# A change to a kernel

A Trainium2 kernel in raw Bass. Each change is traced through the code before it is run; then its result is given, and at the end why.

## The inputs

From the reference program:

~~~python
D_MODEL = 1024
BATCH = 1
SEQ = 1024
DEPTH = 2
DEC_BATCH = 8
DEC_SEQ = 4
PAST_LEN = 2048
PAGE_SIZE = 128
N_MIXERS = 4
GROUP_W = D_MODEL // N_MIXERS
HEAD_DIM = 64
N_HEADS = GROUP_W // HEAD_DIM
CONV_W = 3
DIL_PAIRS = ((128, 1), (512, 4), (2048, 16))
DIL_BLOCK = 128
MAX_WINDOW = 2048
DSA_TOPK = 256
DSA_QBLOCK = 128
IDX_HEADS = 4
IDX_DIM = 32
CHUNK = 128
GMLP_GROUPS = 4
ROPE_THETA = 500000.0
ROPE_FRAC = 4
D_FF = -(-8 * D_MODEL // (3 * 256)) * 256
EPS = 1e-6
SPLIT_SIZES = (GROUP_W,) * 9 + (IDX_HEADS * IDX_DIM, IDX_DIM, IDX_HEADS) + (GROUP_W,) * 2
PROJ_COLS = sum(SPLIT_SIZES)
ATTN_SCALE = HEAD_DIM ** -0.5
kernel_name = "hymba_conv_dilated_dsa_gmlp_step"
_drawn_inputs = setup_inputs
def setup_inputs(seed: int = 0) -> dict:
    key = jax.random.key(seed)
    ks = jax.random.split(key, 24)
    n_pages = PAST_LEN // PAGE_SIZE
    n_pool = (5 * DEC_BATCH * n_pages) // 4
    wb = min(MAX_WINDOW, PAST_LEN)
    def nrm(k, shape, s=1.0):
        return s * jax.random.normal(k, shape, jnp.float32)
    perm = jax.random.permutation(ks[8], n_pool)
    page_table = perm[:DEC_BATCH * n_pages].reshape(DEC_BATCH, n_pages).astype(jnp.int32)
    return {
        "x_prompt": nrm(ks[0], (BATCH, SEQ, D_MODEL)),
        "x_sample": nrm(ks[1], (DEC_BATCH, DEC_SEQ, D_MODEL)),
        "cache_conv_a": nrm(ks[2], (DEPTH, DEC_BATCH, CONV_W - 1, GROUP_W)),
        "cache_k_b": nrm(ks[3], (DEPTH, DEC_BATCH, wb, N_HEADS, HEAD_DIM)),
        "cache_v_b": nrm(ks[4], (DEPTH, DEC_BATCH, wb, N_HEADS, HEAD_DIM)),
        "cache_k_c": nrm(ks[5], (DEPTH, n_pool, PAGE_SIZE, N_HEADS, HEAD_DIM)),
        "cache_v_c": nrm(ks[6], (DEPTH, n_pool, PAGE_SIZE, N_HEADS, HEAD_DIM)),
        "cache_kidx_c": nrm(ks[7], (DEPTH, n_pool, PAGE_SIZE, IDX_DIM)),
        "page_table": page_table,
        "w_in": nrm(ks[9], (DEPTH, D_MODEL, PROJ_COLS), D_MODEL ** -0.5),
        "conv_w_a": nrm(ks[10], (DEPTH, CONV_W, GROUP_W), 0.5),
        "ln_g_d": 1.0 + nrm(ks[11], (DEPTH, GROUP_W), 0.05),
        "ln_b_d": nrm(ks[12], (DEPTH, GROUP_W), 0.02),
        "w_s_d": nrm(ks[13], (DEPTH, GMLP_GROUPS, CHUNK, CHUNK), CHUNK ** -0.5),
        "b_s_d": 1.0 + nrm(ks[14], (DEPTH, GMLP_GROUPS, CHUNK), 0.1),
        "w_o": nrm(ks[15], (DEPTH, D_MODEL, D_MODEL), D_MODEL ** -0.5),
        "w_gate": nrm(ks[16], (DEPTH, D_MODEL, D_FF), D_MODEL ** -0.5),
        "w_up": nrm(ks[17], (DEPTH, D_MODEL, D_FF), D_MODEL ** -0.5),
        "w_down": nrm(ks[18], (DEPTH, D_FF, D_MODEL), D_FF ** -0.5),
        "g_pre_mix": 1.0 + nrm(ks[19], (DEPTH, D_MODEL), 0.05),
        "g_post_mix": 1.0 + nrm(ks[20], (DEPTH, D_MODEL), 0.05),
        "g_pre_ffn": 1.0 + nrm(ks[21], (DEPTH, D_MODEL), 0.05),
        "g_post_ffn": 1.0 + nrm(ks[22], (DEPTH, D_MODEL), 0.05),
    }
def setup_inputs(seed=0):
    import zlib
    import numpy as np
    out = dict(_drawn_inputs(seed))
    spreads = {}
    factors = {'ln_b_d': 2.872}
    for name, (base, spread) in spreads.items():
        noise = np.random.default_rng([zlib.crc32(name.encode()), seed]).standard_normal(out[name].shape)
        drawn = base * np.exp(spread * noise) if base else spread * noise
        out[name] = __import__('jax').numpy.asarray(drawn.astype(out[name].dtype))
    for name, factor in factors.items():
        out[name] = (out[name] * factor).astype(out[name].dtype)
    return out
~~~

## The kernel

This version passes the check below. Parts that the changes do not touch are left out, as marked.

~~~python
from contextlib import ExitStack, contextmanager
import numpy as np
import concourse.bass as bass
from concourse import mybir
ALU = mybir.AluOpType
ACT = mybir.ActivationFunctionType
AX = mybir.AxisListType
F32 = mybir.dt.float32
BF16 = mybir.dt.bfloat16
I32 = mybir.dt.int32
F32R = mybir.dt.float32r
P = 128
D = 1024
DEPTH = 2
SEQ = 1024
DB, DT = 8, 4
PAST = 2048
PAGE = 128
PAGES = PAST // PAGE
POOL_PAGES = 5 * DB * PAGES // 4
# ... lines 21 to 32 left out
KC = D // P
FC = FF // P
NS = DB * DT
TILES = SEQ // P + 1
PT = SEQ // P
T = SEQ + NS
TH = T // 3
NBANK = 8
C_AH, C_AB, C_AC, C_BQ, C_BK, C_BV, C_CQ, C_CK, C_CV = (i * GW for i in range(9))
C_IX = 9 * GW
IXW = IXH * IXD + IXD + IXH
C_DU = C_IX + IXW
C_DV = C_DU + GW
PROJ = C_DV + GW
FAR_TILES = (PAST - 512) // 16 * DT // P
NEAR_TILES = 512 // P
BT = FAR_TILES + NEAR_TILES
CT = PAGES
BLOCKS = [[(C_IX, IXW)], [(C_CV, GW)], [(C_CQ, GW)], [(C_CK, GW)], [(C_DV, GW)], [(C_AH, P), (C_AC, P)], [(C_AH + P, P), (C_AC + P, P)],
          [(C_BQ, GW)], [(C_BK, GW)], [(C_BV, GW)], [(C_AB, GW)], [(C_DU, GW)]]
KIN = PAST // 512 * DB * P
PAGES_AT = 170720
EARLY_END = PAGES_AT + 4 * (KIN + 2 * KC * GW + P + NS + P + NS + 4 * len(SLOTS))
# ... lines 56 to 61 stand in the diff
    return slice(n * P, n * P + tok(n))
def log_count(gap):
    m = np.zeros(gap.shape, np.float32)
    for window, dil in ((128, 1), (512, 4), (2048, 16)):
        m += (gap >= 0) & (gap <= window) & (gap % dil == 0)
    return np.where(m > 0, np.log(np.maximum(m, 1)), NEG).astype(np.float32)
def constants():
    i = np.arange(P)
    out = {}
    out["ident"] = np.eye(P, dtype=np.float32)
    out["bias_b"] = log_count(SEQ - P + i[:, None] - np.arange(SEQ)[None, :]) / np.float32(SCALE)
    out["causal"] = np.where(i[None, :] <= i[:, None], 0, NEG).astype(np.float32)
    out["tril_t"] = (i[:, None] <= i[None, :]).astype(np.float32)
    r = np.arange(NS)
    b, t = r // DT, r % DT
    row = np.arange(P)
    hb, hh, ht = row // 32 + 4 * (row // 16 % 2), row // DT % NH, row % DT
    far = np.arange(FAR_TILES * P)
    far = far // DT * 16 + far % DT
# ... lines 81 to 104 left out
    pos = np.zeros((TILES, P), np.float32)
# ... lines 106 to 119 left out
def program(nc, io):
    nc.disable_value_cache = True
    with ExitStack() as es:
# ... lines 123 to 142 left out
        c.ps = es.enter_context(nc.psum_tensor("ps", [P, NBANK, 512], F32))
# ... lines 144 to 147 left out
        c.rope_h = sb("rope_h", [P, TILES, HD // 2])
        c.rope_i = sb("rope_i", [P, TILES, IXD // 2])
        c.page_rows, c.rows_next = sb("page_rows", [P, DB * PAGES // 4], I32), sb("rows_next", [P, DB * PAGES // 4], I32)
# ... lines 151 to 171 left out
def load_x(c, st):
    nc, io, ps, xT, hT = c.nc, c.io, c.ps, c.xT, c.hT
    PIECES = ((0, 3), (3, 6), (6, TILES))
    at = lambda p_: slice(PIECES[p_][0] * P, min(PIECES[p_][1] * P, T))
    wide = lambda p_: at(p_).stop - at(p_).start
    xt = nc.alloc_sbuf_tensor_at("x_tok", [P, TILES, D], F32, offset=c.m_at)
# ... lines 178 to 180 left out
    page_step, places, tables = sb("page_step", [P, 1]), sb("places", [1, DB * PAGES]), sb("tables", [1, DB * PAGES], I32)
# ... lines 182 to 184 left out
    x_in = [s(f"in{n}") for n in range(TILES)]
# ... lines 186 to 189 left out
    with nc.Block() as block:
        @block.sync
        def _(sp):
            sp.dma_start(tables[:, :], io["page_table"].rearrange("b p -> (b p)").rearrange("(o n) -> o n", o=1)).then_inc(table_in, 16)
            sp.dma_start(page_step[:, :], io["page_step"]).then_inc(table_in, 16)
            sp.dma_start(c.ident[:, :], io["ident"]).then_inc(ident_in, 16)
            for n in range(TILES):
                src = io["x_prompt"][0, n * P:n * P + P, :] if n < PT else io["x_sample"].rearrange("b t d -> (b t) d")
                sp.dma_start(xt[:tok(n), n, :], src).then_inc(x_in[n], 16)
            sp.dma_start(g, gain(io["g_pre_mix"], 0)).then_inc(g_in, 16)
            load_columns(c, sp, 0, 0)
            load_columns(c, sp, 1, 0)
            load_index_constants(c, sp)
            sp.dma_start(c.rope_h[:, :, :], io["rope_h"].rearrange("p (n w) -> p n w", n=TILES)).then_inc(rope_in, 16)
            sp.dma_start(c.rope_i[:, :, :], io["rope_i"].rearrange("p (n w) -> p n w", n=TILES)).then_inc(rope_in, 16)
            for p_, (_, end) in enumerate(PIECES):
                sp.wait_ge(kept_1, end)
                sp.wait_ge(kept_2, end)
                sp.dma_start(c.xpark.rearrange("p (k t) -> p k t", k=KC)[:, :, at(p_)], xT[:, :, at(p_)]).then_inc(c.x_parked if p_ < 2 else c.x_last_parked, 16)
            sp.wait_ge(g_in, 16)
            sp.wait_ge(rope_in, 32)
        @block.gpsimd
        def _(pool):
# ... lines 213 to 219 stand in the diff
            def turn(*tiles):
                for n in tiles:
                    m = tok(n)
                    pe.wait_ge(x_in[n], 16)
                    for half in range(2):
                        i = 2 * n + half
                        if i >= NB_TURN:
                            j = i - NB_TURN
                            pe.wait_ge(kept_2 if j % 2 else kept_1, j // 2 + 1)
                        for q in range(4):
                            k = 4 * half + q
                            ins = pe.transpose(ps[:, i % NB_TURN, q * P:q * P + m], xt[:m, n, k * P:(k + 1) * P], c.ident[:m, :m])
                        ins.then_inc(turned, 1)
            def total(p_):
                if p_:
                    pe.wait_ge(rooted, p_)
                for k in range(KC):
                    pe.wait_ge(squared, KC * p_ + k + 1)
# ... lines 238 to 240 left out
            pe.matmul(ps[:, 7, 0:DB * PAGES], c.ones[0:1, :], places[:, :], start=True, stop=True).then_inc(spread, 1)
# ... lines 242 to 248 left out
        def _(act):
# ... lines 250 to 253 left out
            def keep(*tiles):
                for n in tiles:
# ... lines 256 to 281 left out
        def _(dve):
            def keep(*tiles):
                for n in tiles:
# ... lines 285 to 298 left out
            for q in range(4):
                rows = slice(32 * q, 32 * q + 32)
                dve.tensor_scalar(c.page_rows[rows, :], ps[rows, 7, 0:DB * PAGES].rearrange("p (e q) -> p e q", q=4)[:, :, q],
                                  float(PAGE // 4), page_step[rows, 0:1], ALU.mult, ALU.add).then_inc(rows_set, 1)
            dve.wait_ge(rows_set, 4)
            dve.tensor_scalar(c.rows_next[:, :], c.page_rows[:, :], (DEPTH - 1) * POOL_PAGES * PAGE // 4, None, ALU.add)
# ... lines 305 to 309 left out
def mixer_buffers(c, st):
# ... lines 311 to 316 left out
    c.v = {"b": sb("v_b", [P, TILES, GW]), "c": sb("v_c", [P, TILES, GW])}
    c.chunk = {"b": 2, "c": 4}
    c.wi = sb("wi", [P, TILES, IXH])
    c.mask_c = sb("mask_c", [P, P * PT * (PT + 1) // 2], BF16)
    c.mask_s = sb("mask_s", [NS, PAST + NS], BF16)
    c.vn = sb("vn", [P, TILES, GW])
# ... lines 323 to 326 left out
def early_buffers(c, sem):
# ... lines 328 to 339 left out
    c.ki_sem, c.const_in = [sem(f"ki_in{ch}") for ch in range(PAST // 512)], sem("ix_const_in")
# ... lines 341 to 357 left out
def gather_index_page(c, pool, i, rows):
    page_keys = c.io["cache_kidx_c"].rearrange("l g (j c) d -> (l g j) (c d)", c=4)
    ch, b = i // DB, i % DB
    e = b * (PAST // 512) + ch
    pool.indirect_dma_start(c.ki_in[:, ch, b, :], None, page_keys,
                            bass.IndirectOffsetOnAxis(ap=rows[:, e:e + 1], axis=0)).then_inc(c.ki_sem[ch], 16)
def mask_at(n):
    return slice(P * n * (n + 1) // 2, P * (n + 1) * (n + 2) // 2)
def mix_in(c, st):
    nc, io, ps, hT, l = c.nc, c.io, c.ps, c.hT, c.l
# ... lines 368 to 375 left out
    st6, mv, ln_r = sb("ln_stats", [P, TILES, 6]), sb("ln_mv", [P, TILES, 2]), sb("ln_r", [P, TILES])
# ... lines 377 to 381 left out
    w_cols = sb("wi_col", [P, 1])
    late_v, late_e = c.vn[:, :, :].rearrange("p n t -> p (n t)"), c.ext_p[:, :, :].rearrange("p k t -> p (k t)")
    relu = late_v[:, 0:2048].rearrange("p (h t) -> p h t", h=IXH)
    ixz = late_v[:, 0:1024].rearrange("p (b t) -> p b t", b=DB)
# ... lines 386 to 389 left out
    ki_t = late_e[:, 0:1024].rearrange("p (b t) -> p b t", b=DB)
# ... lines 391 to 417 left out
    proj_done, freed_act, freed_dve = s("proj_done"), s("proj_freed_act"), s("proj_freed_dve")
    rope_1, rope_2, roped = s("rope_1"), s("rope_2"), s("roped")
    tp_done, tp_freed = s("tp_done"), s("tp_freed")
    staged_out = [s(f"staged_out{i}") for i in range(NSTAGE)]
    v_out = s("v_out")
    mv_set, mv_done, ln_rooted, ln_inv, ln_1, ln_2, ln_done, stats_done = (
        s(f"ln_{n}") for n in ("set", "mv", "rooted", "inv", "1", "2", "done", "stats_done"))
    heads_done, relud, relu_used = s("ix_heads"), s("ix_relu"), s("ix_relu_used")
    names = ("zeroed", "qi4", "ixq_turned", "ixf", "ixz", "w_col", "ki_turned", "ki_copied", "s_heads", "s_relu", "s_sum",
             "s_kept", "step", "cand", "counted", "ended", "unsigned", "sel", "united", "mask")
    q = {n: s(f"ix_{n}") for n in names}
    buf_turned, buf_set, ws_turned, ws_masked, w4_made, w4_masked, gated, gate_kept = (
        s(f"side_{n}") for n in ("buf_turned", "buf_set", "ws_turned", "ws_masked", "w4_made", "w4_masked", "gated", "gate_kept"))
    tap, state_set, state_turned, state_copied, state_out = (s(f"conv_{n}") for n in ("tap", "state_set", "state_turned", "state_copied", "state_out"))
    blocks = BLOCKS
    IX, CV, CQ, CK, DV, A0, A1, BQ, BK, BV, AB, DU = range(len(blocks))
    ROWS = (IX, CV, CQ, CK, DV, BQ, BK, BV)
    loads, at_w = [], [0, 0]
# ... lines 436 to 443 stand in the diff
    first = {g: min(i for i, u in enumerate(units) if u[0] == g) for g in range(len(blocks))}
    block_end = [max(i for i, u in enumerate(units) if u[0] == g) + 1 for g in range(len(blocks))]
    roping = [i for i, (g, n, _) in enumerate(units) if g in (IX, CQ, CK, BQ, BK)]
    rope_at = {i: r for r, i in enumerate(roping)}
    NTP = len(roping)
    TURN_LAG = 4
# ... lines 450 to 458 stand in the diff
    jobs = [("step", j) for j in range(BITS)] + [("end", 0)] + [("mask", j) for j in range(len(MASKED))]
    cost = {"step": lambda j: 5000, "end": lambda j: 8000, "mask": lambda j: 500 + 4.6 * (NKS if MASKED[j] == "s" else (MASKED[j] + 1) * P)}
    ends = [sum(cost[kind](j) for kind, j in jobs[:x + 1]) for x in range(len(jobs))]
    due, done_by = -10000, {}
    for i in range(SPREAD_AT, NU):
        due += ((3500 if units[i][1] < PT else 1500) - (900 if i in rope_at else 0)) if units[i][0] in ROWS else 4300
        done_by[i] = sum(e <= due for e in ends)
    left = slice(NEXT_LEFT if l else FIRST_LEFT, T)
    wide = left.stop - left.start
    assert T0 * P <= FIRST_LEFT and T0 * P <= NEXT_LEFT
    NORM_AT = T0 - 1
    g_y, g_x, rstd_y, rstd_x = c.gains[:, 2, :], c.gains[:, 3, :], c.rstd_y[:, 0:wide], c.rstd_x[:, 0:wide]
    left_inv, left_scaled, left_x, left_sq, left_sum, left_root, left_inv_x, left_h = (
        s(f"left_{n}") for n in ("inv", "scaled", "x", "sq", "sum", "root", "inv_x", "h"))
    bank = [i % 2 if i < SPREAD_AT else (0, 1, 5, 6, 7)[(i - SPREAD_AT) % 5] for i in range(NU)]
    turn_bank = [2 if i + TURN_LAG < SPREAD_AT or r % 2 else 4 for r, i in enumerate(roping)]
    turned_before = [max((x for x in range(r) if turn_bank[x] == turn_bank[r]), default=None) for r in range(NTP)]
# ... lines 476 to 482 stand in the diff
        return sum(units[roping[x]][0] in (IX, CK, BK) for x in range(r) if x % NSTAGE == e)
    def kv_rows(name, n):
        if n < PT:
            return io["p_" + name][l][0].rearrange("s h d -> s (h d)")[n * P:(n + 1) * P]
        return io["s_" + name][l].rearrange("b t h d -> (b t) (h d)")
    def kidx_rows(n):
        return io["p_kidx_c"][l][0][n * P:(n + 1) * P] if n < PT else io["s_kidx_c"][l].rearrange("b t d -> (b t) d")
    with nc.Block() as block:
        @block.sync
        def _(sp):
            sp.dma_start(late_e[:, 1024:2048], io["own_col"]).then_inc(in_, 16)
            if l:
                sp.wait_ge(left_x, KC)
                sp.dma_start(c.xpark.rearrange("p (k t) -> p k t", k=KC)[:, :, left], c.xT[:, :, left]).then_inc(c.x_last_parked, 16)
            nv = 0
            for i, (g, n, _) in enumerate(units):
                m = tok(n)
                if g in (CV, BV):
                    wait_freed(sp, i)
                    sp.dma_start(kv_rows("v_c" if g == CV else "v_b", n), c.v["c" if g == CV else "b"][:m, n, :]).then_inc(v_out, 16)
                    nv += 1
                if i in rope_at:
                    r = rope_at[i]
                    sp.wait_ge(roped, r + 1)
                    if g == IX:
                        sp.dma_start(kidx_rows(n), stage[:m, r % NSTAGE, 4 * IXD:5 * IXD]).then_inc(staged_out[r % NSTAGE], 16)
                    elif g in (CK, BK):
# ... lines 510 to 513 left out
                if i == SPREAD_AT:
                    sp.wait_ge(q["ki_turned"], HC)
# ... lines 516 to 526 left out
                    sp.dma_start(own_step, io["own_step"]).then_inc(late_in, 16)
                if i == first[BV]:
                    sp.wait_ge(ln_done, TILES)
                    sp.dma_start(io["s_v_d"][l].rearrange("b t n -> (b t) n"), c.vn[:NS, PT, :]).then_inc(v_out, 16)
                    nv += 1
                    sp.wait_ge(state_copied, 1)
                    sp.dma_start(io["p_conv_a"][l].rearrange("b i n -> (b i) n"), state_t[0:2, :]).then_inc(state_out, 16)
                    sp.dma_start(io["s_conv_a"][l].rearrange("b i n -> (b i) n"), state_t[2:NST, :]).then_inc(state_out, 16)
            sp.wait_ge(v_out, 16 * nv)
            sp.wait_ge(state_out, 32)
            for ch in range(HC):
                sp.wait_ge(ki_sem[ch], 16 * DB)
            for e in range(NSTAGE):
                sp.wait_ge(staged_out[e], 16 * staged(NTP, e))
        @block.tensor
        def _(pe):
            def project(i):
                g, n, th = units[i]
                if i == 0 or units[i - 1][0] != g:
# ... lines 546 to 552 stand in the diff
                    if n == parts_at(g):
                        for k in range(KC):
                            pe.matmul(ps[k % 4 * NS:k % 4 * NS + NS, bank[i], GW:GW + w], hT[:, k, cols(PT)], W[:, g % 2, k, 0:w],
                                            start=(k < 4), stop=(k >= 4), skip_group_check=True)
                    if n == PT:
                        pe.wait_ge(in_, NCONST)
                        pe.wait_ge(part_kept, ROWS.index(g) + 1)
                        pe.matmul(ps[:m, bank[i], 0:w], sum_heads[:, :], part[:, 0:w], start=True, stop=True).then_inc(proj_done, 1)
                        return
                    for k in range(KC):
                        ins = pe.matmul(ps[:m, bank[i], 0:w], hT[:, k, cols(n)], W[:, g % 2, k, 0:w], start=(k == 0), stop=(k == KC - 1))
                else:
                    for k in range(KC):
                        ins = pe.matmul(ps[:, bank[i], 0:TH], W[:, g % 2, k, n * P:(n + 1) * P], hT[:, k, th * TH:(th + 1) * TH],
                                        start=(k == 0), stop=(k == KC - 1))
                ins.then_inc(proj_done, 1)
            def turn(r):
                g, n, _ = units[roping[r]]
                m = tok(n)
# ... lines 572 to 574 left out
                if g == IX:
# ... lines 576 to 578 left out
                for e, src in enumerate(srcs):
                    a = e * P
                    ins = pe.transpose(ps[:, turn_bank[r], a:a + m], src, c.ident[:m, :m])
                ins.then_inc(tp_done, 1)
            def index_heads(k):
                n, a, w = chunks[k]
                pe.wait_ge(tp_freed, n + 1)
                if k:
                    pe.wait_ge(relud, IXH * k)
                for h in range(IXH):
                    ins = pe.matmul(ps[:, 4 + h, 0:w], c.qiT[32 * h:32 * h + 32, cols(n)], c.kiT[32 * h:32 * h + 32, a:a + w], start=True, stop=True)
                ins.then_inc(heads_done, 1)
            def turn_queries():
                pe.wait_ge(q["qi4"], 1)
                for h in range(IXH):
                    ins = pe.transpose(ps[:, 3, h * NS:(h + 1) * NS], qi4[:, h, :, :].rearrange("p r d -> p (r d)"), c.ident[:NS, :NS])
                pe.wait_ge(in_, NCONST)
                pe.matmul(ps[:, 3, P:P + IXH], rep_heads[:, :], c.wi[:NS, PT, :], start=True, stop=True).then_inc(q["ixq_turned"], 1)
# ... lines 597 to 604 stand in the diff
                    ins = pe.transpose(ps[:, 4 + b // 2, a:a + P], c.ki_in[:, ch, b, :], c.ident[:, :])
                ins.then_inc(q["ki_turned"], 1)
# ... lines 607 to 616 stand in the diff
                if ch:
                    pe.wait_ge(q["s_kept"], ch)
                w = 512 if ch < HC else NS
                pe.matmul(ps[:NS, 3, 0:w], sum_heads[:, :], R[:, 0:w], start=True, stop=True).then_inc(q["s_sum"], 1)
            def new_heads():
                pe.wait_ge(q["s_relu"], HC)
                pe.matmul(ps[:, 4, 0:NS], ixf[0:32, :], c.kiT[0:32, SEQ:T], start=True, stop=True).then_inc(q["s_heads"], 1)
            def turn_const(k):
                if k == 0:
                    pe.wait_ge(late_in, NLATE)
                    for e in range(2):
                        ins = pe.transpose(ps[:, 3, e * 16:e * 16 + 16], buf[:, e * P:(e + 1) * P], c.ident[:16, :16])
                    ins.then_inc(buf_turned, 1)
                elif k == 1:
                    pe.wait_ge(buf_set, 1)
                    for g in range(4):
                        ins = pe.transpose(ps[:, 3, g * P:(g + 1) * P], ws[:, g, :], c.ident[:, :])
                    ins.then_inc(ws_turned, 1)
# ... lines 635 to 637 left out
            def gate(x):
# ... lines 639 to 643 left out
                tiles = range(2 * x, min(2 * x + 2, TILES))
                for k in range(2):
                    if tiles[0] < PT:
# ... lines 647 to 650 left out
                    pe.matmul(out, of_half, bias, start=(k == 0), stop=False, skip_group_check=True)
                for j, n in enumerate(tiles):
                    m = tok(n)
                    pe.wait_ge(ln_done, n + 1)
                    for g in range(4):
                        out = ps[64 * (g % 2):64 * (g % 2) + 64, 3, g // 2 * 2 * P + j * P:g // 2 * 2 * P + j * P + m]
                        ins = pe.matmul(out, c.vn[:m, n, g * 64:(g + 1) * 64], wT[:, g, :] if n < PT else w4[:, g, :],
                                        start=False, stop=True, skip_group_check=True)
                ins.then_inc(gated, 1)
            def turn_state():
                pe.wait_ge(w4_masked, 4)
                pe.wait_ge(state_set, 3)
                for k in range(2):
                    ins = pe.transpose(ps[:NST, 3, k * P:(k + 1) * P], state[:, k, :], c.ident[:, :])
                ins.then_inc(state_turned, 1)
            for i in range(NU):
                if i - TURN_LAG in rope_at:
                    turn(rope_at[i - TURN_LAG])
                project(i)
                if i == NORM_AT:
                    for k in range(KC):
                        pe.wait_ge(left_sq, k + 1)
                        ins = pe.matmul(ps[:, 7, 0:wide], c.ones[:, :], hT[:, k, left], start=(k == 0), stop=(k == KC - 1))
                    ins.then_inc(left_sum, 1)
                if CHUNK_AT <= i < SAMPLE_AT:
                    index_heads(i - CHUNK_AT)
# ... lines 677 to 692 stand in the diff
                if i == TAP_AT + 2:
                    turn_state()
                if 0 <= i - GATE_AT < NGATE:
                    gate(i - GATE_AT)
        @block.scalar
        def _(act):
            def unload(i):
                g, n, th = units[i]
                act.wait_ge(proj_done, i + 1)
                if g in ROWS:
                    m = tok(n)
                    if n == parts_at(g):
                        w = sum(x for _, x in blocks[g])
                        act.activation(part[:, 0:w], ps[:, bank[i], GW:GW + w], ACT.Copy).then_inc(part_kept, 1)
                    src = ps[:m, bank[i], :]
                    if i in rope_at:
                        r = rope_at[i]
                        if r >= NSTAGE:
# ... lines 711 to 713 left out
                        w = IXW if g == IX else GW
                        dst = stage[:m, r % NSTAGE, 0:w]
                    else:
                        w = GW
                        dst = c.vn[:m, n, :] if g == DV else c.v["c" if g == CV else "b"][:m, n, :]
# ... lines 719 to 744 left out
            def copy_pages(ch):
                act.wait_ge(q["ki_turned"], ch + 1)
                if ch:
                    act.wait_ge(q["s_heads"], ch)
                act.activation(ki_t[:, :, :].rearrange("p (r e) t -> p r (e t)", r=4), ps[:, 4:8, 0:2 * P], ACT.Copy).then_inc(q["ki_copied"], 1)
# ... lines 750 to 754 left out
            def unturn(r):
                g, n, _ = units[roping[r]]
# ... lines 757 to 760 left out
            def keep_gate(x):
                act.wait_ge(gated, x + 1)
                m = 2 * P if 2 * x + 1 < TILES else NS
                act.activation(c.mT[:, 6:8, 2 * x * P:2 * x * P + m], ps[:, 3, :].rearrange("p (k t) -> p k t", k=2)[:, :, 0:m],
                               ACT.Copy).then_inc(gate_kept, 1)
            def background(kind, j):
                if kind == "step":
                    count_step(j)
                elif kind == "end":
# ... lines 770 to 772 left out
                elif j:
                    make_mask(j - 1)
            def make_mask(j):
                x = MASKED[j]
                act.wait_ge(q["united"], j + 1)
                if x == "s":
                    act.activation(junk[x][:, 0:PAST].rearrange("p (h t n) -> p h t n", h=HC, t=4),
                                   score[x][:, 0:PAST].rearrange("p (h n t) -> p h t n", h=HC, t=4), ACT.Copy, bias=NEG, scale=-NEG)
                    act.activation(junk[x][:, PAST:], score[x][:, PAST:], ACT.Copy, bias=NEG, scale=-NEG).then_inc(q["mask"], 1)
                    return
                act.activation(junk[x], score[x], ACT.Copy, bias=NEG, scale=-NEG).then_inc(q["mask"], 1)
            done = 0
            for i in range(NU):
                if i - TURN_LAG in rope_at and units[i - TURN_LAG][0] != IX:
                    unturn(rope_at[i - TURN_LAG])
                if not of_dve[i]:
                    unload(i)
                if i < 3:
                    square_left(*((0, 1, 2), (3, 4), (5, 6, 7))[i])
                if i == NORM_AT:
                    root_left()
# ... lines 794 to 801 stand in the diff
                if 0 <= i - GATE_AT < NGATE:
                    keep_gate(i - GATE_AT)
                while done < done_by.get(i, 0):
                    background(*jobs[done])
                    done += 1
            while done < len(jobs):
                background(*jobs[done])
                done += 1
# ... lines 810 to 815 stand in the diff
                m = tok(n)
                pool.tensor_scalar(c.vn[:m, n, :], c.vn[:m, n, :], mv[:m, n, 0:1], ln_r[:m, n:n + 1],
                                   ALU.subtract, ALU.mult).then_inc(ln_1, 1)
            for n in range(TILES):
                m = tok(n)
                pool.wait_ge(ln_1, n + 1)
                pool.tensor_tensor(c.vn[:m, n, :], c.vn[:m, n, :], ln_g[:m], ALU.mult).then_inc(ln_2, 1)
            for n in range(TILES):
                m = tok(n)
                pool.wait_ge(ln_2, n + 1)
                pool.tensor_tensor(c.vn[:m, n, :], c.vn[:m, n, :], ln_b[:m], ALU.add).then_inc(ln_done, 1)
            for j, x in enumerate(MASKED):
                pool.wait_ge(q["sel"], j + 1)
                pool.tensor_tensor(score[x], score[x], junk[x], ALU.add).then_inc(q["united"], 1)
            for ch in range(HC):
                pool.wait_ge(ki_sem[ch], 16 * DB)
            pool.dma_reset(range(ki_sem[0].num, ki_sem[-1].num + 1))
        @block.vector
        def _(dve):
# ... lines 835 to 840 left out
            def rotate(i):
                g, n, _ = units[i]
                r = rope_at[i]
                m, e = tok(n), rope_at[i] % NSTAGE
                H, w, tab = (5, IXD, c.rope_i) if g == IX else (4, HD, c.rope_h)
# ... lines 846 to 859 left out
                if g == IX:
# ... lines 861 to 869 left out
            def unload(r):
                g, n, _ = units[roping[r]]
# ... lines 872 to 875 left out
                if n == T0:
# ... lines 877 to 885 left out
                        dve.tensor_scalar(I[:, a:a + w], relu[:, h, 0:w], c.wi[:, n, 0:1], None, ALU.mult).then_inc(relu_used, 1)
                    else:
                        dve.wait_ge(relu_used, IXH * k + h)
                        dve.scalar_tensor_tensor(out=I[:, a:a + w], in0=relu[:, h, 0:w], scalar=c.wi[:, n, h:h + 1],
                                                 in1=I[:, a:a + w], op0=ALU.mult, op1=ALU.add).then_inc(relu_used, 1)
                if a + w == (n + 1) * P:
                    dve.wait_ge(relu_used, IXH * (k + 1))
                    step(dve.tensor_tensor(I[:, n * P:], I[:, n * P:], causal[:, :], ALU.add))
            def place_queries():
                dve.wait_ge(roped, TILES)
                dve.tensor_copy(qi4[:, :, :, :], qi_tok.rearrange("p (h d) -> p h d", h=IXH).unsqueeze(2)
                                .to_broadcast([NS, IXH, 4, IXD])).then_inc(q["qi4"], 1)
                dve.wait_ge(q["ixq_turned"], 1)
                dve.tensor_copy(ixf, ps[:, 3, 0:P]).then_inc(q["ixf"], 1)
                dve.wait_ge(q["ixf"], 1)
                dve.tensor_tensor(ixz[:, :, :], ixf.unsqueeze(1).to_broadcast([P, DB, P]), own[:, :, :], ALU.mult).then_inc(q["ixz"], 1)
                for h in range(IXH):
                    ins = dve.tensor_copy(w_cols[32 * h:32 * h + 32, :], ps[32 * h:32 * h + 32, 3, P + h:P + h + 1])
# ... lines 904 to 910 stand in the diff
                    dve.tensor_scalar(R[:, 0:NS], ps[:, 4, 0:NS], 0.0, w_cols[:, 0:1], ALU.max, ALU.mult).then_inc(q["s_relu"], 1)
# ... lines 912 to 918 stand in the diff
                if ch == HC:
                    step(dve.tensor_tensor(score["s"][:, PAST:], ps[:NS, 3, 0:NS], new_ok[:, :], ALU.add))
                else:
                    dve.tensor_copy(score["s"][:, ch * 512:(ch + 1) * 512], ps[:NS, 3, :]).then_inc(q["s_kept"], 1)
            def reach(x, value, acc):
                return dve.tensor_scalar(junk[x], score[x], value, None, ALU.is_ge, ALU.add, accum_out=acc)
            def propose(k):
                proposed[0] += 1
                dve.scalar_tensor_tensor(out=cand[:, :], in0=prefix[:, :], scalar=1 << k, in1=flip[:, :],
                                         op0=ALU.bitwise_or, op1=ALU.bitwise_xor).then_inc(q["cand"], 1)
                dve.wait_ge(q["cand"], proposed[0])
            proposed = [0]
            def search_begin():
                dve.wait_ge(q["s_kept"], HC)
                for x in SLOTS:
                    step(reach(x, 0.0, count[:rows[x], at[x]]))
                step(dve.tensor_scalar(sign[:, :], count[:, :], TOPK - 0.5, 2.0, ALU.is_ge, ALU.mult))
                step(dve.tensor_scalar(sign[:, :], sign[:, :], -1.0, None, ALU.add))
# ... lines 937 to 1002 left out
            def set_const(k):
# ... lines 1004 to 1007 left out
                elif k == 1:
# ... lines 1009 to 1020 left out
            def multiply(i):
                g, e, th = units[i]
# ... lines 1023 to 1037 left out
            def background(kind, j):
                if kind == "step":
                    search_step(j)
                elif kind == "end":
# ... lines 1042 to 1056 left out
            def norm_left(*ks):
                for k in ks:
                    dve.scalar_tensor_tensor(out=hT[:, k, left], in0=c.xT[:, k, left], scalar=g_x[:, k:k + 1], in1=rstd_x,
                                             op0=ALU.mult, op1=ALU.mult).then_inc(left_h, 1)
            if l:
                new_x_left()
            dve.memset(mv[:, :, :], 1.0).then_inc(mv_set, 1)
            step(dve.memset(count[:, :], 0.0))
            dve.wait_ge(in_, NCONST)
            for n in range(TOPK // P):
                m = c.mask_c[:, mask_at(n)]
                if n:
                    dve.memset(m[:, 0:n * P], 0.0)
                dve.tensor_copy(m[:, n * P:], causal[:, :])
            dve.wait_ge(mv_set, 1)
            done = 0
            for i in range(NU):
                g, n, th = units[i]
                if i - TURN_LAG in rope_at and units[i - TURN_LAG][0] == IX:
                    unload(rope_at[i - TURN_LAG])
                if i in rope_at:
# ... lines 1078 to 1085 stand in the diff
                    dve.bn_stats(st6[:m, n, :], c.vn[:m, n, :]).then_inc(stats_done, 1)
                    dve.wait_ge(stats_done, n + 1)
                    dve.bn_aggr(mv[:m, n, :], st6[:m, n, :]).then_inc(mv_done, 1)
                if of_dve[i]:
                    multiply(i)
                if i == LN_AT + 1:
                    dve.wait_ge(ln_rooted, 1)
                    dve.reciprocal(ln_r[:, :], ln_r[:, :]).then_inc(ln_inv, 1)
                if CHUNK_AT <= i < SAMPLE_AT:
                    index_scores(i - CHUNK_AT)
# ... lines 1096 to 1108 stand in the diff
                    set_const(i - CONST_AT)
                if i == TAP_AT:
                    set_states()
                if i in (TAP_AT + 2, TAP_AT + 4):
                    taps((i - TAP_AT) // 2 - 1)
                if i == TAP_AT + 3:
                    keep_state()
                while done < done_by.get(i, 0):
                    background(*jobs[done])
                    done += 1
            while done < len(jobs):
                background(*jobs[done])
                done += 1
def attend(c, st):
    nc, io, ps, l = c.nc, c.io, c.ps, c.l
    sb = lambda name, shape, dt=F32: c.sb(name, shape, dt, stack=st)
    s = c.layer_sem
    flat, used = c.hT[:, :, :].rearrange("p k t -> p (k t)"), [0]
# ... lines 1127 to 1138 left out
    S = sb("scores", [P, 2, 2, SEQ])
# ... lines 1140 to 1152 left out
    tiles = {"b": BT, "c": CT}
    QB = 4
    qz = {x: of_h(2, DB, 32) for x in "bc"}
    SS = {x: of_h(tiles[x] * P + NS) for x in "bc"}
# ... lines 1157 to 1189 left out
        before = [j for j in range(i % NSLOT, i + 1, NSLOT)]
# ... lines 1191 to 1207 left out
    pgroups = [(x, a, min(4, tiles[x] - a)) for x in order for a in range(0, tiles[x], 4)]
# ... lines 1209 to 1275 left out
    with nc.Block() as block:
# ... lines 1277 to 1291 left out
        def _(pool):
            for i in range(2 * NK):
                which, x, ci, _, _, b = items[i]
                if x == "c":
                    e = b * len(chunks["c"]) + ci
                    wait_slot(pool, i)
                    pool.indirect_dma_start(slots[i % NSLOT], None, pages[which],
                                            bass.IndirectOffsetOnAxis(ap=c.page_rows[:, e:e + 1], axis=0)).then_inc(by_pool[i % NSLOT], 16)
# ... lines 1300 to 1304 left out
        def _(pe):
# ... lines 1306 to 1322 left out
            def values(j):
# ... lines 1324 to 1327 left out
                for t in range(n + 1):
                    for hh in range(2):
                        h = 2 * p + hh
                        pe.matmul(ps[64 * hh:64 * hh + 64, O_BANK, 0:P], c.v[x][:, t, h * HD:(h + 1) * HD], PTs[:, hh, t, :],
                                  start=(t == 0), stop=(t == n), skip_group_check=True)
# ... lines 1333 to 1347 left out
            def quad(Q, hf):
# ... lines 1349 to 1357 left out
                for hp in range(2):
                    for j in range(QB):
                        ins = pe.matmul(ps[32 * j:32 * j + 32, S_BANK, 2 * P * hf:2 * P * hf + w], qz[x][:, hp, b0 + j, :], kt[:, hf, j, hp, 0:w],
                                        start=(u == 0 and hf == 0 and hp == 0), stop=(x == "b" and u == 1 and hp == 1), skip_group_check=True)
                if u and hf and x == "c":
                    pe.wait_ge(q["rep_16"], 1)
                    pe.matmul(ps[:, S_BANK, 0:nt * P], rep_rows_16[:, :], c.mask_s[:, a * P:(a + nt) * P], start=False, stop=True,
                              skip_group_check=True).then_inc(q["qk"], 1)
# ... lines 1366 to 1392 left out
            def value_group(g):
                x, ci, a, nt, b0 = kitems[QB * g]
                u = b0 // QB
                if g in (0, NQ_C):
# ... lines 1397 to 1401 left out
                    for h in range(2):
                        pe.matmul(ps[:, S_BANK, h * GW:(h + 1) * GW], PSs[x][:NS, tiles[x], :], c.v[x][:NS, PT, :],
                                  start=(h == 0), stop=False, skip_group_check=True)
                for j in range(QB):
                    wait_loaded(pe, NK + QB * g + j)
                for t in range(nt):
                    for j in range(QB):
                        src = slots[(NK + QB * g + j) % NSLOT].rearrange("p (t n) -> p t n", t=4)
                        ins = pe.matmul(ps[32 * j:32 * j + 32, S_BANK, u * GW:(u + 1) * GW], PSs[x][:, a + t, 32 * j:32 * j + 32],
                                        src[:, t, :], start=False, stop=(ci == len(chunks[x]) - 1 and t == nt - 1), skip_group_check=True)
# ... lines 1412 to 1422 left out
            for kind, *arg in events:
                if kind == "score":
                    score(*arg)
                elif kind == "turn":
                    for b in arg:
                        turn(b)
                elif kind == "values":
                    values(*arg)
                elif kind == "keys":
                    for e in range(2):
                        turn_keys(arg[0] + e, arg[1])
                elif kind == "quad":
                    quad(*arg)
                elif kind == "new":
                    new_keys(*arg)
                elif kind == "probs":
                    turn_probs(*arg)
                elif kind == "vgroup":
                    value_group(*arg)
                elif kind == "gather":
# ... lines 1443 to 1454 left out
        def _(act):
# ... lines 1456 to 1491 left out
            for kind, *arg in events:
                if kind == "exp":
                    exps(*arg)
                elif kind == "out":
                    keep_inverse(*arg)
                elif kind == "turn":
                    for b in arg:
                        unload(b)
                elif kind == "keys":
                    copy_keys(*arg)
                elif kind == "soft":
                    soft(*arg)
                elif kind == "probs":
                    copy_probs(*arg)
        @block.vector
        def _(dve):
# ... lines 1508 to 1551 left out
            def soft(x):
                xi, N = order.index(x), tiles[x] * P
# ... lines 1554 to 1605 left out
            for kind, *arg in events:
                if kind == "score":
                    bias_scores(*arg)
                elif kind == "ask":
                    place_queries(*arg)
                elif kind == "const":
                    dve.wait_ge(q["const"], 64)
                    dve.tensor_copy(rep_rows_16[:, :], rep_rows[:, :]).then_inc(q["rep_16"], 1)
                elif kind == "rep":
                    invert(*arg)
                elif kind == "out":
                    out(*arg)
                elif kind == "keys":
                    copy_keys(*arg)
                elif kind == "spill":
                    spill(*arg)
                elif kind == "soft":
                    soft(*arg)
                elif kind == "probs":
                    copy_probs(*arg)
                elif kind == "own":
                    own_rows(*arg)
                elif kind == "gather":
# ... lines 1629 to 1631 left out
            dve.tensor_scalar(c.page_rows[:, :], c.page_rows[:, :], POOL_PAGES * PAGE // 4, None, ALU.add)
# ... lines 1633 to 1639 left out
def channel(c, st):
    nc, io, ps, l, xT, mT, hT = c.nc, c.io, c.ps, c.l, c.xT, c.mT, c.hT
# ... lines 1642 to 1645 left out
    bank = lambda b: ps[:, b, 0:TH]
# ... lines 1647 to 1677 left out
    y_halves = [(n, half) for n in range(5) for half in range(2)] + [(n, half) for half in range(2) for n in range(5, TILES)]
# ... lines 1679 to 1720 left out
    with nc.Block() as block:
# ... lines 1722 to 1931 left out
        def _(act):
# ... lines 1933 to 2028 left out
            def square_y(th, *ds):
                for d in ds:
# ... lines 2031 to 2035 left out
                    elif d >= 3:
# ... lines 2037 to 2095 left out
        def _(pool):
# ... lines 2097 to 2139 left out
            for j in range(3, NB + NL):
                rest_of_w(j)
                if not final and j > down_end[-1] + 1 and pages < DB * PAGES // 4:
                    if pages == 0:
                        pool.wait_ge(mm, fin[down_end[-1]])
                    for _ in range(4):
                        gather_index_page(c, pool, pages, c.rows_next)
                        pages += 1
            assert final or pages == DB * PAGES // 4
# ... lines 2149 to 2157 left out
        def _(dve):
# ... lines 2159 to 2186 left out
            for n, (j, th) in enumerate(seq):
# ... lines 2188 to 2202 left out
                elif p_ == 0:
# ... lines 2204 to 2300 left out
~~~

## The check

Each version is built for the chip and then run in the instruction-level simulator with its race detector on. The run must end, and the outputs must be finite and agree with the reference within bounds. A version can fail by a data race, a semaphore race, a deadlock, NaN or inf, wrong values, a read of memory that it has not written, or a refusal by the build. The simulator fills memory that was never written with NaN and refuses most reads of bytes that still belong to an earlier tile. The race detector takes semaphore waits and drains, with what follows from them, as order. Queue order serves between TensorE's matmuls and transposes, except in the row-tile case below; on another engine it does not order a compute instruction's write after an earlier compute instruction's read, whatever the distance. It also counts as data races, when nothing orders them, two engines on one PSUM bank and 32-partition quadrant, reads included; two matmuls from different row tiles of one tiling mode into one bank and quadrant; and two Pool instructions in which different Q7 cores both read or both write the same 16 partitions, the cores being counted from each operand's start partition. A wait on an engine's compute instruction covers its earlier compute instructions. Most reads of SBUF or PSUM bytes last written under another tensor's name are refused, padding included.

## Change 1, to the kernel above

~~~diff
--- before.py
+++ after.py
@@ -56,6 +56,7 @@
 GAINS_AT = 228704
 SBUF_END = 229344
 FIRST_LEFT, NEXT_LEFT = 6 * P, 2 * TH
+FIRST_GATHERS = 20
 def tok(n):
     return P if n < PT else NS
 def cols(n):
@@ -213,7 +214,7 @@
             pool.memset(c.ones[:, :], 1.0).then_inc(ones_set, 1)
             pool.memset(c.eps[:, :], EPS).then_inc(ones_set, 1)
             pool.wait_ge(rows_set, 4)
-            for i in range(DB * PAGES // 4):
+            for i in range(FIRST_GATHERS):
                 gather_index_page(c, pool, i, c.page_rows)
         @block.tensor
         def _(pe):
@@ -436,8 +437,8 @@
     for g, parts in enumerate(blocks):
         at_w[g % 2] += 16 * len(parts)
         loads.append(at_w[g % 2])
-    T0 = 5
-    units = [(g, n, 0) for tiles in (range(T0), range(T0, TILES)) for g in (IX, CV) for n in tiles]
+    T0, T1 = 5, 3
+    units = [(g, n, 0) for g, tiles in ((IX, range(T0)), (CV, range(T1)), (IX, range(T0, TILES)), (CV, range(T1, TILES))) for n in tiles]
     for g in range(CQ, len(blocks)):
         units += [(g, n, 0) for n in range(TILES)] if g in ROWS else [(g, e, th) for e in range(2) for th in range(3)]
     NU = len(units)
@@ -450,9 +451,9 @@
     chunks = [(n, a, min(512, (n + 1) * P - a)) for n in range(TOPK // P, PT) for a in range(0, (n + 1) * P, 512)]
     HC = PAST // 512
     NCONST, NLATE = 16 * 6, 16 * 12
-    CHUNK_AT = 2 * T0
+    CHUNK_AT = T0 + T1
     SAMPLE_AT = CHUNK_AT + len(chunks)
-    SPREAD_AT = SAMPLE_AT + 2 * HC + 3
+    SPREAD_AT = SAMPLE_AT + HC + 3
     BITS = 31
     CONST_AT, LN_AT, TAP_AT, GATE_AT = first[A0], first[A0] + 1, first[BQ] + 1, first[BK]
     NGATE = PT // 2 + 1
@@ -476,7 +477,7 @@
     before = [max((j for j in range(i) if bank[j] == bank[i]), default=None) for i in range(NU)]
     of_dve = [g in (AB, DU) or g in (A0, A1) and n == 1 for g, n, _ in units]
     def parts_at(g):
-        return T0 if g in (IX, CV) else 0
+        return T0 if g == IX else T1 if g == CV else 0
     def wait_freed(eng, i):
         eng.wait_ge(freed_dve if of_dve[i] else freed_act, sum(of_dve[j] == of_dve[i] for j in range(i + 1)))
     def staged(r, e):
@@ -546,7 +547,7 @@
                     pe.wait_ge(w_in[g % 2], loads[g])
                 if before[i] is not None:
                     wait_freed(pe, before[i])
-                if i >= 2 * T0:
+                if i >= T0 + T1:
                     pe.wait_ge(left_h, KC)
                 if g in ROWS:
                     m, w = tok(n), sum(x for _, x in blocks[g])
@@ -597,8 +598,10 @@
             def turn_pages(ch):
                 if ch == 0:
                     pe.wait_ge(relud, IXH * len(chunks))
-                else:
-                    pe.wait_ge(q["s_relu"], ch)
+                elif ch > 1:
+                    pe.wait_ge(q["s_relu"], ch - 1)
+                if ch:
+                    pe.wait_ge(q["ki_copied"], ch)
                 pe.wait_ge(ki_sem[ch], 16 * DB)
                 for b in range(DB):
                     a = b % 2 * P
@@ -607,10 +610,12 @@
             def sample_heads(ch):
                 pe.wait_ge(q["ki_copied"], ch + 1)
                 pe.wait_ge(q["ixz"], 1)
+                if ch:
+                    pe.wait_ge(q["s_relu"], ch)
                 for b in range(DB):
                     for r in range(4):
                         rr = slice(32 * r, 32 * r + 32)
-                        ins = pe.matmul(ps[:, 4 + r, 0:P], ixz[rr, b, :], ki_t[rr, b, :], start=(b == 0), stop=(b == DB - 1), skip_group_check=True)
+                        ins = pe.matmul(ps[:, 4 + r, 2 * P:3 * P], ixz[rr, b, :], ki_t[rr, b, :], start=(b == 0), stop=(b == DB - 1), skip_group_check=True)
                 ins.then_inc(q["s_heads"], 1)
             def sample_sum(ch):
                 pe.wait_ge(q["s_relu"], ch + 1)
@@ -677,16 +682,15 @@
                 k = i - SAMPLE_AT
                 if k == 0:
                     turn_queries()
-                if 0 <= k <= 2 * HC and k % 2 == 0:
-                    if k < 2 * HC:
-                        turn_pages(k // 2)
-                    if k:
-                        sample_sum(k // 2 - 1)
-                if 0 <= k < 2 * HC and k % 2:
-                    sample_heads(k // 2)
-                if k == 2 * HC + 1:
+                if 1 <= k <= HC:
+                    sample_heads(k - 1)
+                if 0 <= k < HC:
+                    turn_pages(k)
+                if 2 <= k <= HC + 1:
+                    sample_sum(k - 2)
+                if k == HC + 1:
                     new_heads()
-                if k == 2 * HC + 2:
+                if k == HC + 2:
                     sample_sum(HC)
                 if 0 <= i - CONST_AT < 3:
                     turn_const(i - CONST_AT)
@@ -794,8 +798,8 @@
                 if CHUNK_AT <= i < SAMPLE_AT:
                     index_relu(i - CHUNK_AT)
                 k = i - SAMPLE_AT
-                if 0 <= k < 2 * HC and k % 2 == 0:
-                    copy_pages(k // 2)
+                if 0 <= k < HC:
+                    copy_pages(k)
                 if i == LN_AT:
                     act.wait_ge(mv_done, TILES)
                     act.activation(ln_r[:, :], mv[:, :, 1], ACT.Sqrt, bias=c.eps[:, 0:1]).then_inc(ln_rooted, 1)
@@ -810,6 +814,9 @@
             make_mask(len(MASKED) - 1)
         @block.gpsimd
         def _(pool):
+            if l == 0:
+                for i in range(FIRST_GATHERS, DB * PAGES // 4):
+                    gather_index_page(c, pool, i, c.page_rows)
             pool.wait_ge(ln_inv, 1)
             pool.wait_ge(late_in, NLATE)
             for n in range(TILES):
@@ -904,7 +911,10 @@
                 ins.then_inc(q["w_col"], 1)
                 dve.wait_ge(q["w_col"], 1)
             def sample_relu(ch):
-                dve.wait_ge(q["s_heads"], ch + 1)
+                if ch + 1 < HC:
+                    dve.wait_ge(q["ki_copied"], ch + 2)
+                else:
+                    dve.wait_ge(q["s_heads"], ch + 1)
                 if ch:
                     dve.wait_ge(q["s_sum"], ch)
                 if ch == HC:
@@ -912,7 +922,7 @@
                     return
                 for r in range(4):
                     ins = dve.tensor_scalar(R.rearrange("p (g j r) -> p g j r", g=4, r=4)[:, :, :, r],
-                                            ps[:, 4 + r, 0:P].rearrange("p (g j) -> p g j", g=4), 0.0, w_cols[:, 0:1], ALU.max, ALU.mult)
+                                            ps[:, 4 + r, 2 * P:3 * P].rearrange("p (g j) -> p g j", g=4), 0.0, w_cols[:, 0:1], ALU.max, ALU.mult)
                 ins.then_inc(q["s_relu"], 1)
             def sample_keep(ch):
                 dve.wait_ge(q["s_sum"], ch + 1)
@@ -1078,8 +1088,7 @@
                     rotate(i)
                 if i == NORM_AT + 1:
                     invert_left()
-                if i in (NORM_AT + 2, NORM_AT + 3):
-                    norm_left(*range(4 * (i - NORM_AT - 2), 4 * (i - NORM_AT - 1)))
+                    norm_left(*range(KC))
                 if g == DV:
                     m = tok(n)
                     wait_freed(dve, i)
@@ -1096,13 +1105,11 @@
                 k = i - SAMPLE_AT
                 if k == 0:
                     place_queries()
-                if 2 <= k <= 2 * HC and k % 2 == 0:
-                    sample_keep(k // 2 - 1)
-                if 0 <= k < 2 * HC and k % 2:
-                    sample_relu(k // 2)
-                if k == 2 * HC + 1:
-                    sample_relu(HC)
-                if k == 2 * HC + 2:
+                if 2 <= k <= HC + 1:
+                    sample_keep(k - 2)
+                if 1 <= k <= HC + 1:
+                    sample_relu(k - 1)
+                if k == HC + 2:
                     sample_keep(HC)
                     search_begin()
                 if 0 <= i - CONST_AT < 3:
~~~

### Trace

1. The hunks, in order.
 - `FIRST_GATHERS = 20`; the gather loop in `load_x` shrinks from 32 trips to 20.
 - `T0, T1 = 5, 3`; new unit order for IX and CV.
 - `CHUNK_AT = T0 + T1`; `SPREAD_AT` counts `HC + 3` rather than `2 * HC + 3`.
 - `parts_at` returns 5 for IX and 3 for CV; the `left_h` wait starts at unit 8.
 - `turn_pages` waits on `s_relu` one lower, plus `ki_copied`.
 - `sample_heads` gains an `s_relu` wait and writes columns 2P:3P of banks 4-7.
 - The PE, ACT and DVE sample schedules take one unit per chunk.
 - Pool issues gathers 20..31 in `mix_in` when `l == 0`.
 - `sample_relu` waits on `ki_copied` for early chunks and reads 2P:3P.
 - `norm_left(*range(KC))` moves to unit `NORM_AT + 1`.

2. Gathers. Trips 0..19 cover `ch` 0 and 1 fully and four of `ch` 2; trips 20..31 bring the rest. Every printed consumer waits for `16 * DB` = 128, which only all eight gathers of a chunk reach, so sharing `ki_sem[2]` between two issue points cannot satisfy a wait early. `page_rows` is written in `load_x`, and Pool itself did `pool.wait_ge(rows_set, 4)` there. Its printed later write is at the end of `attend`, past the `mix_in` waits on `ki_sem`. The late loads on SP follow `sp.wait_ge(q["ki_turned"], HC)`. The gathers precede Pool's first wait and depend on nothing in this block. In layer 1 all 32 come from `rows_next`, as the unchanged assert counts.

3. Unit order. Units 0..4 are IX 0-4, 5..7 CV 0-2, 8..11 IX 5-8, 12..17 CV 3-8, and CQ starts at 18. `block_end` uses a maximum, giving 12 and 18, so a weight slot is not released between the two runs of IX. Before unit 8 only tiles 0..4 are projected, columns below 640; `left` begins at 768 or 704. Unit 8 onward waits for `left_h` of 8.

4. The single buffer `part`. IX fills it at unit 8 (n = 5) and uses it at unit 11 (n = 8). CV fills it at unit 12 (n = 3) and uses it at unit 17. ACT writes the CV part after `proj_done` of 13, which covers PE's read at unit 11. `ROWS.index(g) + 1` gives 1 then 2, the order of the fills.

5. Norm. PE forms `left_sum` at unit 4, ACT runs `root_left` at 4, and DVE runs `invert_left` then `norm_left` at 5; PE needs the result at 8. Is there a wait between the writing of `rstd_x` and the new immediate read? The body of `invert_left` is left out. Formerly the read came at unit 6, and the printed lines between hold no DVE self-wait; a semaphore `left_inv_x` exists for this inverse. The printed lines show no lost wait, though this one cannot be confirmed.

6. Chunks. There are 1+1+2+2+2+2 = 10, at units 8..17, so `SAMPLE_AT` = 18 and `SPREAD_AT` = 25. For n = 5, unit 12 needs `tp_freed` 6; PE turns r = 5 at unit 12 ahead of `index_heads`, and DVE unloads it at the head of unit 12. For n = 7, unit 16 needs the turn made at 14. Bank 7, used by `left_sum`, was read before `left_h`, on which unit 8 waits.

7. Sample pipeline, run by hand (HC = 4).
 - k=0: PE turns pages 0 after `relud` 40; ACT copies 0; DVE makes `ixz`.
 - k=1: PE heads 0 (`ki_copied` 1), pages 1 (`ki_copied` 1). ACT copy 1 needs `ki_turned` 2 and `s_heads` 1. DVE relu 0 needs `ki_copied` 2.
 - k=2: PE heads 1 (`ki_copied` 2, `s_relu` 1), pages 2, sum 0. ACT copy 2. DVE keep 0 needs `s_sum` 1, then relu 1 needs `ki_copied` 3.
 - k=4: PE heads 3 (`ki_copied` 4, `s_relu` 3), sum 2. DVE keep 2, relu 3 on `s_heads` 4.
 - k=5: PE sum 3, then `new_heads` on `s_relu` 4. DVE keep 3, relu 4 on `s_heads` 5.
 - k=6: PE sum 4 on `s_relu` 5; DVE keep 4 and `search_begin`.
 Each wait looks to the same or an earlier unit; no cycle appears.

8. Does relu c see its heads, now that the wait is `ki_copied` c+2? Copy c+1 executes `act.wait_ge(q["s_heads"], ch)` with ch = c+1, so heads c are complete before it. Order follows transitively.

9. Banks 4-7, where the Trainium skill states that any two engines on one bank and quadrant collide, reads included, even at disjoint columns.
 - Relu c against copy c+1: the `ki_copied` c+2 wait.
 - Relu c against copy c+2: copy waits `s_heads` c+2, and heads c+1 waited `s_relu` c+1.
 - Pages c+1 against relu c: relu waits for the copy that follows those pages.
 - Pages c+2 against relu c: `q["s_relu"], ch - 1` gives c+1.
 - Pages c+1 against copy c: `ki_copied` c+1. Heads c against copy c: `ki_copied` c+1.

10. Pages k now follow heads k-1 in one bank on PE without a semaphore. The heads use 32-row tiles and the transposes all 128 rows, which is not two row tiles of one tiling mode, and the columns are 256..383 against 0..255. `value_group` has the same shape in one bank: contraction over NS rows, then over 128. The transposes may clear written-bits of the bank, but each heads group is complete by then; the skill's PSUM page says clearing touches bits and leaves the data.

11. `ki_t`: copy c overwrites it after `s_heads` c, so heads c-1 have read it. `R`: relu c waits `s_sum` c. Bank 3: sum c waits `s_kept` c, and DVE finished `place_queries` through `w_col` before relu 0.

12. After the spread: unit 25 uses bank 0, last used by unit 24, and `before` covers it. The first turn into bank 4 is r = 12 at unit 25, behind PE's `s_relu` 5 wait at unit 24. Bank 5 comes at unit 27. `ixz` lies in `vn`, which DV writes from unit 36, after heads 3 by `proj_done`. By the cost sums the mask jobs fall in BV, long after `LN_AT` = 46, so Pool's order is unharmed.

13. Weighing: no fault was met. The riskiest new access is relu c reading 2P:3P of banks that ACT reads and PE writes for the next chunk; `dve.wait_ge(q["ki_copied"], ch + 2)` closes it with `sample_heads`'s `s_relu` wait. What remains is the unseen end of `invert_left`. The forecast is that the version should pass.

Verdict before the run: it passes the check (chance of passing: 84 in 100).

### Result

The version passed the check. It also gave the right result on a Trainium2 chip.

## Why change 1 passed

A near version failed with a data race:

~~~text
PsumBankConflict: PSUM bank conflict (core 0): Activation READ(ps) and the earlier DVE READ(ps) both use PSUM bank 4, partitions 0-31, and nothing orders them: the earlier instruction is DVE instruction #179 and engine Activation is only synchronized with DVE instructions through #170.
[cut]
~~~

From that version to this one:

~~~diff
--- before.py
+++ after.py
@@ -913,5 +913,5 @@
             def sample_relu(ch):
                 if ch + 1 < HC:
-                    dve.wait_ge(q["ki_turned"], ch + 2)
+                    dve.wait_ge(q["ki_copied"], ch + 2)
                 else:
                     dve.wait_ge(q["s_heads"], ch + 1)
~~~

The easiest place to break was banks 4-7. The old `turn_pages` waited `pe.wait_ge(q["s_relu"], ch)`, so the next chunk's pages, and ACT's copy of them, came after relu. The change lets pages c+1 be turned before relu c runs, so `sample_relu` (DVE, columns 2P:3P) and `copy_pages` (ACT, columns 0:2P) touch the same banks for neighbouring chunks.

`dve.wait_ge(q["ki_copied"], ch + 2)` puts relu c after copy c+1. That copy waits for `s_heads` c+1, so heads c are finished too. Copy c+2 follows relu c, because heads c+1 wait for `s_relu` c+1. The last chunk has no later copy and waits on `s_heads`.

The near version waited on `ki_turned` c+2 in that line. Copy c+1 waits for that same value, so nothing orders the two reads. The message reports this on bank 4, partitions 0-31, with DVE instruction #179 unordered against Activation. The pair is likely relu 0 and copy 1; the message does not name them.

The deciding rule is in the message and agrees with the Trainium skill's PSUM page: two engines on one bank and quadrant collide, reads and disjoint columns included.

The trace in hindsight. The forecast was right. Step 9 decided it, with step 8 for the heads; step 13 named the very line that the near version lacks.

One step is false, harmlessly. Step 12: "the mask jobs fall in BV". Summing `due` from unit 25 gives 138500 before BV and 168000 after it. The steps and the end job cost 163000, so at most 5000 of mask cost fits in BV. If `MASKED` (left out) is tiles 2 to 7 and "s", the masks cost about 32498, most of it due in AB and DU. They still come after `LN_AT`, 46.

Step 5 rested on the omitted body of `invert_left`; the pass settles that doubt for the simulator.

To carry over. When a software pipeline lets the next chunk's transposes into PSUM banks still to be read for the current chunk, check that each engine's read waits on the other engine's read being finished, not merely on the producer that releases both.
